# A change to a kernel

A Trainium2 kernel in raw Bass. Each change is traced through the code before it is run; then its result is given, and at the end why.

## The inputs

From the reference program:

~~~python
D_MODEL = 1024
BATCH = 1
SEQ = 128
DEPTH = 2
DEC_BATCH = 1
DEC_SEQ = 256
PAST_LEN = 128
GRID_W = 64
N_EVEN = (DEPTH + 1) // 2
N_ODD = DEPTH // 2
CHUNK = 128
Q_BLOCK = 128
RET_HEADS = 4
RET_DK = 128
RET_DV = 128
ML_HEADS = 4
ML_DK = 128
ML_DV = 128
GQA_HEADS = 8
GQA_KV_HEADS = 2
GQA_HD = 64
DIFF_HEADS = 4
DIFF_DH = 64
ROPE_THETA = 10000.0
PEER_HEADS = 8
N_KEYS = 128
N_EXPERTS = N_KEYS * N_KEYS
PK_DIM = 256
PK_TOPK = 16
PEER_BLOCK = 128
N_MOD = 6
ALPHA = (2 * DEPTH) ** 0.25
BETA = (8 * DEPTH) ** -0.25
LN_EPS = 1e-5
RMS_EPS = 1e-6
EVEN_WIDTHS = (RET_HEADS * RET_DK, RET_HEADS * RET_DK, RET_HEADS * RET_DV, RET_HEADS * RET_DV,
               ML_HEADS * ML_DK, ML_HEADS * ML_DK, ML_HEADS * ML_DV, ML_HEADS * ML_DV, 4 * ML_HEADS)
EVEN_IN = sum(EVEN_WIDTHS)
EVEN_MIX = RET_HEADS * RET_DV + ML_HEADS * ML_DV
ODD_IN = sum(ODD_WIDTHS)
ODD_MIX = GQA_HEADS * GQA_HD + DIFF_HEADS * 2 * DIFF_DH
~~~

The reference program's inputs, by name, type and shape:

~~~text
x_prompt: float32 [1, 128, 1024]
x_sample: float32 [1, 256, 1024]
state_ret: float32 [1, 1, 2, 4, 128, 128]
state_mlstm_C: float32 [1, 1, 2, 4, 128, 128]
state_mlstm_n: float32 [1, 1, 2, 4, 128]
state_mlstm_m: float32 [1, 1, 2, 4]
cache_gqa_k: float32 [1, 1, 128, 2, 64]
cache_gqa_v: float32 [1, 1, 128, 2, 64]
cache_diff_k: float32 [1, 1, 128, 4, 2, 64]
cache_diff_v: float32 [1, 1, 128, 4, 128]
c: float32 [1, 1024]
c_ctx: float32 [1024]
ada_w: float32 [2, 1024, 6144]
ada_b: float32 [2, 6144]
ln_g: float32 [2, 2, 1024]
ln_b: float32 [2, 2, 1024]
even_w_in: float32 [1, 1024, 4112]
even_b_gate: float32 [1, 16]
ret_decay_logit: float32 [1, 2, 4]
ret_gn_g: float32 [1, 512]
ml_gn_g: float32 [1, 512]
even_w_out: float32 [1, 1024, 1024]
odd_w_in: float32 [1, 1024, 2304]
q_norm_g: float32 [1, 64]
k_norm_g: float32 [1, 64]
diff_lambda: float32 [1, 4, 64]
diff_subln_g: float32 [1, 128]
odd_w_out: float32 [1, 1024, 1024]
peer_w_q: float32 [2, 1024, 2048]
peer_sub_keys: float32 [2, 2, 128, 128]
peer_u: float32 [2, 16384, 1024]
peer_v: float32 [2, 16384, 1024]
~~~

## The kernel

This version passes the check below. Parts that the changes do not touch are left out, as marked.

~~~python
from contextlib import ExitStack
import math
import numpy as np
import concourse.bass as bass
from concourse import mybir
from concourse.alu_op_type import AluOpType as ALU
F32 = mybir.dt.float32
F32R = mybir.dt.float32r
BF16 = mybir.dt.bfloat16
F16 = mybir.dt.float16
U32 = mybir.dt.uint32
ACT = mybir.ActivationFunctionType
AX = mybir.AxisListType.X
P = 128
D = 1024
KB = D // P
TT = 3
T = TT * P
DEPTH = 2
N_MOD = 6
H = 4
HW = H * P
GQ_HEADS, KV_HEADS, HD = 8, 2, 64
# ... lines 24 to 27 left out
CH = 512
# ... lines 29 to 40 left out
COND = (0, 1, 1)
C_IDENT, C_IOTA, C_KEEPF, C_KEEPB, C_RELF, C_RELB = (P * n for n in range(6))
# ... lines 43 to 47 left out
class Steps:
    def __init__(self, eng, sem):
        self.eng, self.sem, self.n = eng, sem, 0
    def mark(self, ins):
        self.n += 1
        ins.then_inc(self.sem, 1)
    def wait(self):
        self.eng.wait_ge(self.sem, self.n)
# ... lines 56 to 58 left out
def build(nc, I, O):
# ... lines 60 to 69 left out
    def sb(st, name, shape, dt=F32):
        return st.enter_context(nc.sbuf_tensor(unique(name), shape, dt))
    def ps(st, name, shape, dt=F32):
        return st.enter_context(nc.psum_tensor(unique(name), shape, dt))
    def sem(st, name):
        s = nc.alloc_semaphore(unique(name))
        taken_sems.append(s)
        return s
    with top:
        X = sb(top, "X", [P, TT, D])
        CST = sb(top, "CST", [P, C_ALL])
        MOD = sb(top, "MOD", [P, DEPTH, N_MOD * KB, 2])
        CT = sb(top, "cond_t", [P, KB, 2])
        CTZ = sb(top, "cond_slots", [P, KB, 14])
        B = sb(top, "ada_b_t", [P, DEPTH * N_MOD * KB])
        GATE = sb(top, "GATE", [P, 2, D])
        LNC = sb(top, "ln_cols", [P, 2, DEPTH * 2, KB])
        FOLD = sb(top, "ln_fold", [P, 2, KB, 2])
        ROOM = -(-nc.sbuf_base // 32) * 32
        WD = nc.dram_tensor("spread_gates", [P, TD // TG, N_KEYS, TG], F32).ap()
        ident = CST[:, C_IDENT:C_IDENT + P]
# ... lines 91 to 104 left out
        def part_columns(pe, PM, ROW, PICK, row, part, turned):
            to = PM[:, part * 16:part * 16 + 16].rearrange("p (q c j) -> p c q j", q=4, c=2)
# ... lines 107 to 122 left out
        def even_project(first_ada, HT, HH, HL, W, w_in, QKT, RV, RG, MVA, MO, LI, FF, RT, rows, KR, MHR, MLR):
            DT, QD, KD, CD = RT
# ... lines 125 to 128 left out
            with ExitStack() as st:
# ... lines 130 to 139 left out
                SG = sb(st, "sigmoid", [P, 2, EVEN_CH])
# ... lines 141 to 145 left out
                E = sb(st, "cond_e", [P, KB, 2])
# ... lines 147 to 153 left out
                SU = EX[:, :, :].rearrange("p (d h) e -> p d h e", d=2)
# ... lines 155 to 157 left out
                QF = cols[:, 11 * P:15 * P].rearrange("p (d t l) -> p d t l", d=2, t=2)
# ... lines 159 to 167 left out
                PM = ps(st, "mod_ps", [P, N_MOD * KB * 2])
                PJ = ps(st, "proj_ps", [P, 4, CH])
# ... lines 170 to 185 left out
                    sem(st, n) for n in ("x_turned", "x_taken", "first_mod_made", "ht_made", "h_split"))
                aw_used, row_ready, turned, rows_zero, pick_made, gate_mod, cols_made, gate_rows, gate_taken = (
# ... lines 188 to 228 left out
                def _(pool):
                    pool.memset(GW[:, :, :], 0.0).then_inc(zeroed, 1)
                    pool.memset(GB[:, :], 0.0).then_inc(zeroed, 1)
                    pool.memset(MVA[:, :, :, P:P + 1], 1.0).then_inc(ones_done, 1)
                    pool.wait_ge(zeroed, 2)
                    pool.wait_ge(first_used, FIRST - 1)
                    for kind, at in enumerate((0, 64, 32, 96)):
                        pool.dma_start(GW[:, :, at:at + H], I["even_w_gate"][kind]).then_inc(gate_in, 16)
                        pool.dma_start(GB[at:at + H, :], I["even_b_gate"][kind]).then_inc(gate_in, 16)
                    pool.wait_ge(ones_done, 1)
                    pool.wait_ge(gates_done, 1)
                    pool.memset(M0[:, :], 0.0).then_inc(rows_zeroed, 1)
                    pool.memset(ONE[:, :], 1.0).then_inc(rows_zeroed, 1)
                    pool.memset(MM[:, :], 0.0).then_inc(rows_zeroed, 1)
                    pool.memset(BB[:, :], 0.0).then_inc(rows_zeroed, 1)
                    pool.memset(SM[:, :, :], 0.0).then_inc(rows_zeroed, 1)
                    pool.wait_ge(rows_zeroed, 5)
                    for d in range(2):
                        pool.dma_start(M0[32 * d:32 * d + H, :], I["state_m"][d]).then_inc(m_in, 16)
                    pool.wait_ge(gate_mod, 1)
                    pool.tensor_copy(COLS[:, :, :, :], MOD[:, 0, 2 * KB:3 * KB, :].unsqueeze(3).broadcast_to([P, KB, 2, P])).then_inc(cols_made, 1)
# ... lines 250 to 415 left out
                def _(act):
# ... lines 417 to 429 left out
                    def k_decayed(h):
# ... lines 431 to 435 left out
                        for i, (t, d) in enumerate(KINDS):
                            ins = act.activation(KR[:, i, :], PJ[:, 3, t * P:(t + 1) * P], ACT.Copy, scale=KD[:, d * H + h:d * H + h + 1])
# ... lines 438 to 452 left out
                    for g in range(PAIRS):
                        act.wait_ge(mod_made, g + 1)
                        for kb in (2 * g, 2 * g + 1):
                            act.wait_ge(xt_taken, kb + 1)
                            for c, at in enumerate((slice(0, P), slice(P, T))):
                                ins = act.activation(HT[:, kb, at], HT[:, kb, at], ACT.Identity, scale=MOD[:, 0, KB + kb, c:c + 1],
                                                     bias=MOD[:, 0, kb, c:c + 1])
# ... lines 460 to 473 left out
                    for n in range(NCH):
                        for i in range(items(n + 1) - items(n)):
                            item = items(n) + i
                            act.wait_ge(item_done, item + 1)
                            if n < NT:
                                act.activation(QKT[:, item, :], PJ[:, item % 4, 0:T], ACT.Copy,
                                               scale=P ** -0.5 if item // 4 % 2 else 1.0).then_inc(item_taken, 1)
# ... lines 481 to 546 left out
                def _(dve):
# ... lines 548 to 575 left out
                    def ret_decays(h):
# ... lines 577 to 581 left out
                        for d in range(2):
                            ins = dve.tensor_tensor(QF[:, d, :, :], QKT[:, h, P:T].rearrange("p (t l) -> p t l", t=2),
                                                    QD[:, d * H + h:d * H + h + 1, :].broadcast_to([P, 2, P]), ALU.mult)
                        ins.then_inc(q_dec, 1)
                    def ret_take(h):
# ... lines 587 to 590 left out
                        for d in range(2):
                            ins = dve.scalar_tensor_tensor(SU[:, d, h, :], S0[:, d, h, :], CD[:, d * H + h:d * H + h + 1],
# ... lines 593 to 644 left out
                    dve.tensor_reduce(PICK[:, :], ident.rearrange("p (j c) -> p c j", j=4), AX, ALU.add).then_inc(pick_made, 1)
                    for kb in range(KB):
                        dve.wait_ge(xt_done, kb + 1)
                        dve.tensor_copy(HT[:, kb, :], PJ[:, kb % 4, 0:T]).then_inc(xt_taken, 1)
# ... lines 649 to 653 left out
                    mods, sums = parts(MOD[:, 0, 0:2 * KB, :]), parts(PM[:, 0:4 * KB].rearrange("p (c j) -> p c j", j=2))
                    bias = B[:, 0:2 * KB].rearrange("p (a k) -> p a k", a=2)
                    for g in range(PAIRS):
# ... lines 657 to 661 left out
                        for kb in (2 * g, 2 * g + 1):
                            dve.wait_ge(ht_made, kb + 1)
                            v.seq(dve.tensor_copy(HH[:, kb, :], HT[:, kb, :]))
                            dve.tensor_tensor(HL[:, kb, :], HT[:, kb, :], HH[:, kb, :].bitcast(F32), ALU.subtract).then_inc(h_split, 1)
                        if g == 0:
                            low_part(1)
                    for n in range(NCH):
# ... lines 669 to 698 left out
                        if n == 6:
# ... lines 700 to 703 left out
                            v.wait()
# ... lines 705 to 709 left out
                        if n == 5:
                            dve.wait_ge(turned, 1)
# ... lines 712 to 714 left out
                    dve.wait_ge(turned, REST // 4)
# ... lines 716 to 722 left out
        def norm_apply(act, t, S, root_in, root_out, scaled, normed):
            act.wait_ge(root_in, t + 1)
            act.activation(S[2][:, t, 2:3], S[2][:, t, 2:3], ACT.Sqrt).then_inc(root_out, 1)
            act.wait_ge(scaled, t + 1)
            for half in range(2):
                x = X[:, t, half * CH:(half + 1) * CH]
                act.activation(x, x, ACT.Identity, scale=S[2][:, t, 2:3], bias=S[2][:, t, 3:4]).then_inc(normed, 1)
        def turn_tile(pe, PO, t, normed, turned):
            for half in range(2):
                pe.wait_ge(normed, 2 * t + half + 1)
                for kb in range(4):
                    at = (4 * half + kb) * P
                    mm = pe.transpose(PO[:, t, half, kb * P:(kb + 1) * P], X[:, t, at:at + P], ident)
                mm.then_inc(turned, 1)
        def fold_tile(act, PO, HT, t, turned, taken, halves=1):
            c = COND[t]
            for half in range(halves):
                act.wait_ge(turned, 2 * t + half + 1)
                for kb in range(4):
                    ins = act.activation(HT[:, t, 4 * half + kb, :], PO[:, t, half, kb * P:(kb + 1) * P], ACT.Identity,
                                         scale=FOLD[:, 0, 4 * half + kb, c:c + 1], bias=FOLD[:, 1, 4 * half + kb, c:c + 1])
            ins.then_inc(taken, 1)
        def split_tile(dve, v, PO, HT, HH, HL, t, turned, taken):
            at, c = slice(t * P, (t + 1) * P), COND[t]
            dve.wait_ge(turned, 2 * t + 2)
            for kb in range(4, KB):
                v.mark(dve.tensor_scalar(HT[:, t, kb, :], PO[:, t, 1, (kb - 4) * P:(kb - 3) * P], FOLD[:, 0, kb, c:c + 1],
                                         FOLD[:, 1, kb, c:c + 1], ALU.mult, ALU.add))
            v.wait()
# ... lines 752 to 783 stand in the diff
            to = f if stay else x
            v.seq(dve.tensor_tensor(f, f, GATE[:, COND[t], at], ALU.mult))
            v.seq(dve.scalar_tensor_tensor(to, x, ALPHA, f, ALU.mult, ALU.add))
            v.seq(dve.bn_stats(S[1][:, half, :], to))
        def norm_root(dve, v, t, S, root_in):
            v.seq(dve.bn_aggr(S[2][:, t, 0:2], S[1][:, :, :].rearrange("p a b -> p (a b)")))
            dve.tensor_scalar_add(S[2][:, t, 2:3], S[2][:, t, 1:2], LN_EPS).then_inc(root_in, 1)
        def norm_scale(dve, v, t, S, root_out, scaled):
            dve.wait_ge(root_out, t + 1)
            v.seq(dve.reciprocal(S[2][:, t, 2:3], S[2][:, t, 2:3]))
            dve.tensor_scalar(S[2][:, t, 3:4], S[2][:, t, 0:1], S[2][:, t, 2:3], -1.0, ALU.mult, ALU.mult).then_inc(scaled, 1)
            dve.wait_ge(scaled, t + 1)
        def restore_x(pool, LN, row_in, step, done):
            pool.wait_ge(row_in, 32)
            for t in range(TT):
                pool.tensor_tensor(X[:, t, :], X[:, t, :], LN[:, 0, :], ALU.mult).then_inc(step, 1)
                pool.wait_ge(step, t + 1)
# ... lines 801 to 812 stand in the diff
                ML = nc.alloc_sbuf_tensor_at(unique("mix_lo"), [P, TT, KB, P], F32R, offset=at)[:, :, :, :]
                WHC = sb(st, "w_out_hi", [P, 4, CH], F32R)[:, :, :]
                WL = nc.alloc_sbuf_tensor_at(unique("w_out_lo"), [P, 2, KB, CH], F32R, offset=w_at)[:, :, :, :]
# ... lines 816 to 821 left out
                PF = ps(st, "f_ps", [P, TT, 2, CH])
                normed, x_turned, x_taken, scaled = (sem(st, n) for n in ("normed", "x_turned", "x_taken", "scaled"))
                (row_in, v_step, root_in, root_out, hr_in, hr_out, mix_ready, turned, mix_hi, taken, w_hi, w_lo, ret_first, ret_done, f_done) = (
                    sem(st, n) for n in ("rows_in", "v_step", "root_in", "root_out", "hr_in", "hr_out", "mix_ready", "turned", "mix_hi_ready",
                                         "taken", "w_hi_ready", "w_lo_ready", "ret_first_done", "ret_done", "f_done"))
# ... lines 827 to 833 left out
                def _(sp):
                    load_ahead(sp, ahead)
                    sp.wait_ge(ret_done, 1)
                    load_ahead(sp, behind)
                @block.tensor
                def _(pe):
                    def turn_mix(t):
                        pe.wait_ge(mix_ready, t + 1)
                        if t >= 2:
                            pe.wait_ge(taken, t - 1)
                        for h in range(H):
                            mm = pe.transpose(PT[:, t % 2, h * P:(h + 1) * P], MIX[:, t, h, :], ident)
                        mm.then_inc(turned, 1)
                    def products(t, n, k):
                        if t == 0 and k % 2 == 0:
                            pe.wait_ge(w_lo, PIECES.index((n, k)) + 1)
                        to = slice(t * P, (t + 1) * P)
                        hi, lo = (MHR[:, k, to], MLR[:, t, k, :]) if k < H else (MH[:, k - H, to], ML[:, t, k - H, :])
                        for part, (m, w) in enumerate(((hi, high(n, k)), (hi, WL[:, n, k:k + 1, :]), (lo, high(n, k)))):
                            mm = pe.matmul(PF[:, t, n, :], m, w.rearrange("p a n -> p (a n)"),
                                           start=(k == 0 and part == 0), stop=(k == KB - 1 and part == 2), skip_group_check=True)
                        return mm
                    def first_products():
                        to = slice(0, P)
                        for part, (m, w) in enumerate(((MHR[:, :, to], WH[0, 0]), (MLR[:, 0], WH[0, 0]), (MHR[:, :, to], WL[:, 0]))):
                            for k in range(H):
                                if part == 2 and k % 2 == 0:
                                    pe.wait_ge(w_lo, PIECES.index((0, k)) + 1)
                                pe.matmul(PF[:, 0, 0, :], m[:, k, :], w[:, k, :], start=(k == 0 and part == 0), stop=False, skip_group_check=True)
                    for n in range(2):
                        for t in range(TT):
                            if (n, t) == (0, 0):
                                first_products()
                                continue
                            for k in range(H):
                                mm = products(t, n, k)
# ... lines 870 to 894 stand in the diff
                        n, k = PIECES[p]
                        if (n, k) == (1, 4):
                            act.wait_ge(ret_first, 1)
                        act.activation(high(n, k, 2), W[:, n, k:k + 2, :], ACT.Copy).then_inc(w_hi, 1)
                    def head_root(t):
                        act.wait_ge(hr_in, t + 1)
                        r = HR[:, t * H:(t + 1) * H]
                        act.activation(r, r, ACT.Sqrt).then_inc(hr_out, 1)
                    def mix_high(t):
                        act.wait_ge(turned, t + 1)
# ... lines 905 to 919 left out
                    act.wait_ge(wq_in[0], 16)
                    for b in range(2):
                        act.activation(WQH[:, b], WQ[:, 0, :, b * P:(b + 1) * P], ACT.Copy).then_inc(first_w, 1)
# ... lines 923 to 938 stand in the diff
                    def w_low(p):
                        n, k = PIECES[p]
                        if p >= MADE:
                            dve.wait_ge(w_hi, p - MADE + 1)
                        dve.tensor_tensor(WL[:, n, k:k + 2, :], W[:, n, k:k + 2, :], high(n, k, 2).bitcast(F32), ALU.subtract).then_inc(w_lo, 1)
                    def head_norm(t):
# ... lines 945 to 947 left out
                        v.wait()
                        for h in range(H):
                            v.mark(dve.bn_aggr(HM[:, a + h, :], HS[:, a + h, :]))
                        v.wait()
# ... lines 952 to 954 left out
                        for h in range(H):
                            m = MIX[:, t, h, :]
                            v.mark(dve.tensor_scalar(m, m, HM[:, a + h, 0:1], HR[:, a + h:a + h + 1], ALU.subtract, ALU.mult))
                        v.wait()
                        dve.wait_ge(row_in, 16)
                        m = MIX[:, t, :, :].rearrange("p h e -> p (h e)")
                        dve.tensor_tensor(m, m, GN[:, :], ALU.mult).then_inc(mix_ready, 1)
                    def mix_low(t):
# ... lines 963 to 968 stand in the diff
                    w_low(2)
                    w_low(3)
# ... lines 971 to 974 left out
                    w_low(6)
                    w_low(7)
# ... lines 977 to 1001 stand in the diff
                ML = nc.alloc_sbuf_tensor_at(unique("mix_lo"), [P, TT, KB, P], F32R, offset=at)[:, :, :, :]
                WH = [nc.alloc_sbuf_tensor_at(unique("w_out_hi"), [P, 4, CH], F32R, offset=ROOM + o)[:, :, :] for o in (160256, 168448)]
# ... lines 1004 to 1007 left out
                PF = ps(st, "f_ps", [P, TT, 2, CH])
                normed, x_turned, x_taken, scaled = (sem(st, n) for n in ("normed", "x_turned", "x_taken", "scaled"))
                (v_step, root_in, root_out, turned, mix_hi, taken, w_hi, w_lo, f_done) = (
                    sem(st, n) for n in ("v_step", "root_in", "root_out", "turned", "mix_hi_ready", "taken", "w_hi_ready", "w_lo_ready",
                                         "f_done"))
# ... lines 1013 to 1020 left out
                def _(sp):
                    load_ahead(sp, ahead)
                    sp.wait_ge(turned, 2 * TT)
                    load_ahead(sp, behind)
                @block.tensor
                def _(pe):
                    def turn_mix(n):
                        t, half = divmod(n, 2)
                        if n >= 2:
                            pe.wait_ge(taken, n - 1)
                        for k in range(4):
                            mm = pe.transpose(PT[:, n % 2, k * P:(k + 1) * P], MIX[:, t, 4 * half + k, :], ident)
                        mm.then_inc(turned, 1)
                    def first_products():
                        to = slice(0, P)
# ... lines 1036 to 1040 left out
                        for half in range(2):
# ... lines 1042 to 1044 left out
                            pe.wait_ge(taken, 1)
                            for k in range(2 * half, 2 * half + 2):
                                pe.matmul(PF[:, 0, 0, :], ML[:, 0, k, :], high(0, k).rearrange("p a n -> p (a n)"), start=False, stop=False)
                    def products(t, n, k):
                        if t == 0 and k % 2 == 0:
                            pe.wait_ge(w_lo, (n * KB + k) // 2 + 1)
                        for part, (m, w) in enumerate(((MH[:, k, t * P:(t + 1) * P], high(n, k)), (MH[:, k, t * P:(t + 1) * P], low(n, k)),
                                                       (ML[:, t, k, :], high(n, k)))):
                            mm = pe.matmul(PF[:, t, n, :], m, w.rearrange("p a n -> p (a n)"),
                                           start=(k == 0 and part == 0), stop=(k == KB - 1 and part == 2))
                        return mm
                    turn_mix(0)
                    turn_mix(1)
                    for t in range(TT):
                        for half in range(2):
                            if (t, half) == (0, 0):
                                first_products()
                            else:
                                pe.wait_ge(taken, 2 * t + half + 1)
                                for k in range(4 * half, 4 * half + 4):
                                    mm = products(t, 0, k)
                            if half == 1:
                                mm.then_inc(f_half, 1)
                            if t + 1 < TT:
                                turn_mix(2 * t + 2 + half)
# ... lines 1070 to 1085 stand in the diff
                        n, k = divmod(2 * p, KB)
                        if p == 0:
                            act.wait_ge(w_in, 32)
                        if p == 6:
                            act.wait_ge(f_half, TT)
                        act.activation(high(n, k, 2), W[:, n, k:k + 2, :], ACT.Copy).then_inc(w_hi, 1)
                    def mix_high(n):
                        t, half = divmod(n, 2)
                        act.wait_ge(turned, n + 1)
# ... lines 1095 to 1110 left out
                    act.wait_ge(wq_in[0], 16)
                    for b in range(2):
                        act.activation(WQH[:, b], WQ[:, 0, :, b * P:(b + 1) * P], ACT.Copy).then_inc(first_w, 1)
# ... lines 1114 to 1129 stand in the diff
                    def w_low(p):
                        n, k = divmod(2 * p, KB)
                        dve.wait_ge(w_hi, p + 1)
                        dve.tensor_tensor(low(n, k, 2), W[:, n, k:k + 2, :], high(n, k, 2).bitcast(F32), ALU.subtract).then_inc(w_lo, 1)
                    def mix_low(n):
                        t, half = divmod(n, 2)
# ... lines 1136 to 1141 stand in the diff
                    mix_low(1)
                    w_low(2)
                    w_low(3)
# ... lines 1145 to 1148 left out
                    w_low(5)
                    mix_low(5)
                    w_low(6)
# ... lines 1152 to 1169 stand in the diff
            def at(self, name, offset, shape, dt=F32):
                n = math.prod(shape[1:]) * (2 if dt in (BF16, F16) else 4)
                assert offset % 32 == 0 and offset + n <= self.size, (name, offset, n, self.size)
                return nc.alloc_sbuf_tensor_at(unique(name), shape, dt, offset=self.base + offset)[(slice(None),) * len(shape)]
# ... lines 1174 to 1178 left out
        def hidden_products(pe, PH_, UH, UL, HH, HL, n, uh, ul, g_done, h_done):
# ... lines 1180 to 1184 left out
            for k in range(KB):
                for part, (u, x) in enumerate(((UH, HH), (UH, HL), (UL, HH))):
                    mm = pe.matmul(PH_[:, b, 0:T], u[:, b, k * P:(k + 1) * P], x[:, k, :],
                                   start=(k == 0 and part == 0), stop=(k == KB - 1 and part == 2))
            mm.then_inc(h_done, 1)
        def peer_front(l, M, shared, rows, ada):
            (HH, HL, U, UH, UL, HG, V0, W0, PH_, HD, u_in, uh, ul, h_done, g_done, w0_in, WQ, KEY, wq_in, key_in, hg_out, WQH, PQ) = shared
            PICK0, IDIG, IDXV, IDXG, ACT0 = rows
            with ExitStack() as st:
# ... lines 1194 to 1221 left out
                R = M.at("second_gated", M.phase + 12288, [P, 3, 2, 16, P], F16)
# ... lines 1223 to 1237 left out
                PS = ps(early, "score_ps", [P, CH])
                if ada is not None:
# ... lines 1240 to 1243 left out
                    PM = ps(early, "mod_ps", [P, N_MOD * KB * 2])
# ... lines 1245 to 1298 left out
                def _(pool):
                    restore_x(pool, LN, ln_in, x_step, x_back)
                    if ada is not None:
                        pool.wait_ge(aw_used, PIECES)
                    pool.tensor_copy(COLS[:, :, :, :], MOD[:, l, 5 * KB:6 * KB, :].unsqueeze(3).broadcast_to([P, KB, 2, P])).then_inc(cols_made, 1)
                    pool.wait_ge(cols_made, 1)
# ... lines 1305 to 1509 left out
                def _(dve):
# ... lines 1511 to 1572 left out
                    def key_sums(t, c):
                        ins = dve.tensor_reduce(GS[:, t, 1 + c, :], EQ[:, :, :], AX, ALU.add)
# ... lines 1575 to 1611 left out
                    def one_hots(h):
# ... lines 1613 to 1622 left out
                        for part, g in enumerate((G1, G2)):
                            ins = dve.tensor_tensor(pairs(R[:, h % 3, part]), pairs(R[:, h % 3, 1]), each(g), ALU.mult)
# ... lines 1625 to 1696 left out
        def peer_experts(l, M, shared, rows, out, behind, follow):
            (HH, HL, U, UH, UL, HG, V0, W0, PH_, HD, u_in, uh, ul, h_done, g_done, w0_in, WQ, KEY, wq_in, key_in, hg_out, WQH, PQ) = shared
            PICK0, IDIG, IDXV, IDXG, ACT0 = rows
            with ExitStack() as st:
# ... lines 1701 to 1707 left out
                S = (None, M.at("ln_stats", M.phase + 71616, [P, 2, 6]), M.at("ln_moments", M.phase + 71680, [P, TT, 4]))
# ... lines 1709 to 1716 left out
                HT = M.at("next_ht", M.phase, [P, TT, KB, P])
                if out is None:
                    NHH, NHL, OW, ow_in, OWH, OWL, Z = follow
                    ow_hi, ow_lo, h_hi, h_ready, first_done, first_taken = (sem(st, n) for n in (
                        "odd_w_hi_ready", "odd_w_lo_ready", "next_h_hi", "next_h_ready", "first_odd_done", "first_odd_taken"))
                V, W = (V0, V1), (W0, W1)
                PO = ps(st, "out_ps", [P, TT, 2, CH])
# ... lines 1724 to 1730 left out
                x_ready, x_step, x_last, f_half = sem(st, "x_ready"), sem(st, "x_step"), sem(st, "x_last"), sem(st, "f_half_done")
# ... lines 1732 to 1738 left out
                SET = 2
# ... lines 1740 to 1805 left out
                def _(pe):
# ... lines 1807 to 1814 left out
                    def row_sums(s):
                        groups = range(SET * s, SET * s + SET)
# ... lines 1817 to 2072 left out
        def peer_buffers(l):
            M = Map(ROOM, nc.sbuf_usable_end - ROOM)
# ... lines 2075 to 2077 left out
            HG = M.at("hidden_ring", 0, [P, 2, 4, T])
            HH = M.at("h_hi", 12288, [P, KB, T], F32R)
            HL = M.at("h_lo", 24576, [P, KB, T], F32R)
            U = tuple(M.at(f"u_slot{n}", M.u + 16384 * n, [P, JC, KB * P]) for n in range(2))
            WQ = M.at("peer_wq", M.wq, [P, 2, KB, 256])
            KEY = M.at("keys_t", M.wq + 16384, [P, 2, N_KEYS])
# ... lines 2084 to 2089 left out
            WQH = M.at("wq_hi", M.wq_hi, [P, 2, KB, P], F32R)
            UH = M.at("u_hi", M.u + 32768, [P, 2, KB * P], F32R)
            with ExitStack() as banks:
                PH_ = ps(banks, "hidden_ps", [P, 2, CH])
                PQ = ps(banks, "q_ps", [P, 2, CH])
            return M, HH, HL, U, HG, WQ, KEY, u_in, wq_in, key_in, WQH, UH, PH_, PQ, wq, u, key
        def peer(l, buffers, out=None, behind=(), follow=None):
            with ExitStack() as st:
                M, HH, HL, U, HG, WQ, KEY, u_in, wq_in, key_in, WQH, UH, PH_, PQ = buffers[:14]
# ... lines 2099 to 2102 left out
                HD = nc.dram_tensor(unique("hidden"), [P, N_KEYS // 4, 4, T], F32).ap()
# ... lines 2104 to 2114 left out
        def odd_project(HH, HL, W, w_in, WH, WL, Z, GS, LN, COLS, ctx):
            with ExitStack() as st:
# ... lines 2117 to 2123 left out
                MS = sb(st, "mean_square", [P, TT, NN])
                RO = sb(st, "rotated", [P, 4, ROPE_HEADS, 32])
                assert nc.sbuf_base <= ROOM + ODD_SPLIT
                PJ = ps(st, "proj_ps", [P, 4, CH])
# ... lines 2128 to 2132 left out
                g_in, done, taken, v_step, root_in, root_out, rows_ready, out_st = (
# ... lines 2134 to 2136 left out
                def _(sp):
                    sp.dma_start(LN[:, 0, :], spread(I["ln_g"][0, 1:2, :], D)).then_inc(ln_in, 16)
                    sp.dma_start(LN[:, 1, :], spread(I["ln_b"][0, 1:2, :], D)).then_inc(ln_in, 16)
                    for n in range(READY_LOW + SLOTS, NCH):
                        sp.wait_ge(w_lo, 2 * (n - SLOTS - READY_LOW) + 2)
                        sp.dma_start(W[n % SLOTS], I["odd_w"][n]).then_inc(w_in[n % SLOTS], 16)
                    sp.dma_start(CK[:, 0, :], I["cache_gk"]).then_inc(c_in, 16)
                    for g in range(2):
                        sp.dma_start(CK[:, 1, g * HD:(g + 1) * HD], I["cache_gk"][:, (1 - g) * HD:(2 - g) * HD]).then_inc(c_in, 16)
                    sp.dma_start(CK[:, 2:6, :].rearrange("p b n -> p (b n)"), I["cache_dk"]).then_inc(c_in, 16)
                    sp.dma_start(CV[:, 0:P], I["cache_gv"]).then_inc(c_in, 16)
                    sp.dma_start(CV[:, P:5 * P], I["cache_dv"]).then_inc(c_in, 16)
                    sp.dma_start(LB[:, :], spread(I["diff_lambda"], 4 * HD)).then_inc(l_in, 16)
                    sp.dma_start(SG[:, :], spread(I["diff_subln_g"], P)).then_inc(l_in, 16)
                    sp.wait_ge(rows_ready, 1)
                    sp.wait_ge(taken, TT * (NCH - 1) + 1 - TAKEN)
                    sp.dma_start(O["new_gk"], Z[:, 0, 512:640]).then_inc(out_st, 16)
                    sp.dma_start(O["new_dk"], Z[:, 0, 1152:1664]).then_inc(out_st, 16)
                    sp.dma_start(O["new_gv"], Z[:, 0, 1664:1792]).then_inc(out_st, 16)
                    sp.dma_start(O["new_dv"], Z[:, 0, 1792:2304]).then_inc(out_st, 16)
                    sp.wait_ge(out_st, 64)
                @block.gpsimd
                def _(pool):
                    pool.tensor_copy(COLS[:, :, :, :], MOD[:, 1, 2 * KB:3 * KB, :].unsqueeze(3).broadcast_to([P, KB, 2, P])).then_inc(cols_made, 1)
                    restore_x(pool, LN, ln_in, x_step, x_back)
                    pool.wait_ge(cols_made, 1)
# ... lines 2163 to 2213 left out
                def _(dve):
# ... lines 2215 to 2237 left out
                    def rotate():
                        dve.wait_ge(taken, TT * ROPE_CH - TAKEN)
                        for t in range(TT):
# ... lines 2241 to 2252 left out
                            for g in range(2):
                                ins = dve.tensor_copy(GS[:, t, g * HD:(g + 1) * HD], Z[:, t, 512 + (1 - g) * HD:512 + (2 - g) * HD])
# ... lines 2255 to 2269 left out
        def attend(Z, GS, MIX, ctx, ahead):
            with ExitStack() as st:
# ... lines 2272 to 2274 left out
                E = sb(st, "exp_s", [P, 2, 2, 3 * P])
# ... lines 2276 to 2303 left out
                def _(sp):
                    load_ahead(sp, ahead)
# ... lines 2306 to 2494 left out
                def _(sp):
                    sp.dma_start(C0[:, :, :, :], I["state_mlstm"]).then_inc(s_in, 16)
                    load_ahead(sp, ahead)
                    sp.dma_start(O["new_m"][0], NM[0:H, P - 1:P]).then_inc(out_st, 16)
                    sp.dma_start(O["new_m"][1], NM[32:32 + H, 0:1]).then_inc(out_st, 16)
                    sp.wait_ge(nc_taken, H)
                    sp.dma_start(O["new_mlstm"], NC[:, :, :, :]).then_inc(out_st, 16)
                    sp.wait_ge(out_st, 48)
# ... lines 2503 to 2599 left out
                def _(pool):
                    for n, (t, d) in enumerate(scale_in):
                        pool.wait_ge(q_exp, n + 1)
                        q = QS[:, t - 1, d, :, :]
                        pool.tensor_tensor(q, q, QKT[:, 2 * H:3 * H, t * P:(t + 1) * P], ALU.mult).then_inc(q_ready, 1)
                    for n in range(N):
                        t, h = divmod(n, H)
                        pool.wait_ge(num_taken, n + 1)
                        pool.tensor_tensor(MIX[:, t, h, :], HB[:, n % 4, :], MO[:, t, h * P:(h + 1) * P], ALU.mult).then_inc(mixed, 1)
                    pool.wait_ge(mixed, N)
# ... lines 2610 to 2680 left out
            HT = sb(ev, "HT", [P, KB, T])
# ... lines 2682 to 2713 left out
                HH = sb(pr, "h_hi", [P, KB, T], F32R)
                HL = sb(pr, "h_lo", [P, KB, T], F32R)
# ... lines 2716 to 2730 left out
        next_h = tuple(nc.alloc_sbuf_tensor_at(unique(n), [P, KB, T], F32R, offset=ROOM + o)[:, :, :] for n, o in (("h_hi", 12288), ("h_lo", 24576)))
# ... lines 2732 to 2781 left out
        at = pos[t * P:(t + 1) * P]
# ... lines 2783 to 2842 left out
    I = {n: nc.dram_tensor(f"in_{n}", v.shape, mybir.dt.from_np(v.dtype), kind="ExternalInput").ap()
         for n, v in arrays.items()}
# ... lines 2845 to 2853 left out
~~~

## The check

Each version is built for the chip and then run in the instruction-level simulator with its race detector on. The run must end, and the outputs must be finite and agree with the reference within bounds. A version can fail by a data race, a semaphore race, a deadlock, NaN or inf, wrong values, a read of memory that it has not written, or a refusal by the build. The simulator fills memory that was never written with NaN and refuses most reads of bytes that still belong to an earlier tile. The race detector takes semaphore waits and drains, with what follows from them, as order. Queue order serves between TensorE's matmuls and transposes, except in the row-tile case below; on another engine it does not order a compute instruction's write after an earlier compute instruction's read, whatever the distance. It also counts as data races, when nothing orders them, two engines on one PSUM bank and 32-partition quadrant, reads included; two matmuls from different row tiles of one tiling mode into one bank and quadrant; and two Pool instructions in which different Q7 cores both read or both write the same 16 partitions, the cores being counted from each operand's start partition. A wait on an engine's compute instruction covers its earlier compute instructions. Most reads of SBUF or PSUM bytes last written under another tensor's name are refused, padding included.

## Change 1, to the kernel above

~~~diff
--- before.py
+++ after.py
@@ -752,32 +752,13 @@
             dve.wait_ge(taken, t + 1)
             v.seq(dve.tensor_copy(HH[:, :, at], HT[:, t, :, :]))
             v.seq(dve.tensor_tensor(HL[:, :, at], HT[:, t, :, :], HH[:, :, at].bitcast(F32), ALU.subtract))
-        def high_tile(act, HT, HH, t, taken, h_hi):
-            act.wait_ge(taken, t + 1)
-            act.activation(HH[:, :, t * P:(t + 1) * P], HT[:, t, :, :], ACT.Copy).then_inc(h_hi, 1)
-        def low_tile(dve, HT, HH, HL, t, h_hi, h_lo):
-            at = slice(t * P, (t + 1) * P)
-            dve.wait_ge(h_hi, t + 1)
-            dve.tensor_tensor(HL[:, :, at], HT[:, t, :, :], HH[:, :, at].bitcast(F32), ALU.subtract).then_inc(h_lo, 1)
         def front_groups(PQ, PH_, WQH, UH):
             return ([(PQ[:, b, :], WQH[:, b]) for b in range(2)]
                     + [(PH_[:, b, :], UH[:, b, :].rearrange("p (k n) -> p k n", k=KB)) for b in range(2)])
-        def first_parts(pe, to, w, h):
-            for k in range(KB):
-                pe.matmul(to[:, 0:T], w[:, k, :], h[:, k, :], start=(k == 0), stop=False, skip_group_check=True)
         def last_parts(pe, to, w, h, last):
             for k in range(KB):
                 mm = pe.matmul(to[:, 0:T], w[:, k, :], h[:, k, :], start=False, stop=(last and k == KB - 1), skip_group_check=True)
             return mm
-        def fold_high_tile(dve, v, PO, HT, HH, t, turned, taken, h_hi):
-            at, c = slice(t * P, (t + 1) * P), COND[t]
-            dve.wait_ge(turned, 2 * t + 2)
-            for kb in range(4, KB):
-                v.mark(dve.tensor_scalar(HT[:, t, kb, :], PO[:, t, 1, (kb - 4) * P:(kb - 3) * P], FOLD[:, 0, kb, c:c + 1],
-                                         FOLD[:, 1, kb, c:c + 1], ALU.mult, ALU.add))
-            v.wait()
-            dve.wait_ge(taken, t + 1)
-            dve.tensor_copy(HH[:, :, at], HT[:, t, :, :]).then_inc(h_hi, 1)
         def norm_half(dve, v, f, t, half, S, stay=False):
             at = slice(half * CH, (half + 1) * CH)
             x = X[:, t, at]
@@ -801,12 +782,79 @@
                 pool.tensor_tensor(X[:, t, :], X[:, t, :], LN[:, 1, :], ALU.add).then_inc(done, 1)
             pool.wait_ge(done, TT)
         def norm_tiles(st):
-            return (sb(st, "ln_tmp", [P, D]), sb(st, "ln_stats", [P, 2, 6]), sb(st, "ln_moments", [P, TT, 4]))
+            return (sb(st, "ln_tmp", [P, D]), sb(st, "ln_stats", [P, TT, 2, 6]), sb(st, "ln_moments", [P, TT, 4]))
+        def of_tile(S, t):
+            return (S[0], S[1][:, t], S[2])
+        HALF_KB = KB // 2
+        def fold_half(eng, PO, to, t, half):
+            c = COND[t]
+            for i in range(HALF_KB):
+                kb = HALF_KB * half + i
+                x, scale, bias = PO[:, t, half, i * P:(i + 1) * P], FOLD[:, 0, kb, c:c + 1], FOLD[:, 1, kb, c:c + 1]
+                if half == 0:
+                    ins = eng.activation(to[:, kb, :], x, ACT.Identity, scale=scale, bias=bias)
+                else:
+                    ins = eng.tensor_scalar(to[:, kb, :], x, scale, bias, ALU.mult, ALU.add)
+            return ins
+        def tail_act(act, PF, HT, HH, S, root_in, root_out, scaled, normed, x_turned, x_taken, half_taken, h_hi_rest):
+            norm_apply(act, 0, S, root_in, root_out, scaled, normed)
+            fold_tile(act, PF, HT, 0, x_turned, x_taken, 2)
+            norm_apply(act, 1, S, root_in, root_out, scaled, normed)
+            act.wait_ge(x_turned, 3)
+            fold_half(act, PF, HT[:, 1], 1, 0).then_inc(x_taken, 1)
+            act.wait_ge(x_taken, 2)
+            act.activation(HH[:, 0:HALF_KB, P:2 * P], HT[:, 1, 0:HALF_KB, :], ACT.Copy).then_inc(h_hi_rest, 1)
+            act.wait_ge(root_in, TT)
+            act.activation(S[2][:, 2, 2:3], S[2][:, 2, 2:3], ACT.Sqrt).then_inc(root_out, 1)
+            act.wait_ge(scaled, TT)
+            x = X[:, 2, 0:CH]
+            act.activation(x, x, ACT.Identity, scale=S[2][:, 2, 2:3], bias=S[2][:, 2, 3:4]).then_inc(normed, 1)
+            act.wait_ge(x_turned, 5)
+            fold_half(act, PF, HH[:, :, 2 * P:T], 2, 0).then_inc(h_hi_rest, 1)
+            act.wait_ge(half_taken, 1)
+            act.activation(HH[:, HALF_KB:KB, P:2 * P], HT[:, 1, HALF_KB:KB, :], ACT.Copy).then_inc(h_hi_rest, 1)
+            fold_half(act, PF, HT[:, 2], 2, 0).then_inc(x_taken, 1)
+            act.wait_ge(x_taken, 3)
+        def tail_low(pool, HT, HH, HL, h_hi, h_hi_rest, h_lo):
+            for t, ready, n in ((0, h_hi, 1), (1, h_hi_rest, 4)):
+                at = slice(t * P, (t + 1) * P)
+                pool.wait_ge(ready, n)
+                pool.tensor_tensor(HL[:, :, at], HT[:, t, :, :], HH[:, :, at].bitcast(F32), ALU.subtract).then_inc(h_lo, 1)
+        def tail_high(dve, HT, HH, x_taken, h_hi):
+            dve.wait_ge(x_taken, 1)
+            dve.tensor_copy(HH[:, :, 0:P], HT[:, 0, :, :]).then_inc(h_hi, 1)
+        def tail_dve(dve, v, PF, HT, HH, HL, S, root_in, root_out, scaled, x_turned, x_taken, half_taken, h_hi_rest, h_lo):
+            norm_root(dve, v, 2, of_tile(S, 2), root_in)
+            norm_scale(dve, v, 2, S, root_out, scaled)
+            x = X[:, 2, CH:D]
+            dve.tensor_scalar(x, x, S[2][:, 2, 2:3], S[2][:, 2, 3:4], ALU.mult, ALU.add).then_inc(scaled, 1)
+            dve.wait_ge(x_turned, 4)
+            fold_half(dve, PF, HT[:, 1], 1, 1).then_inc(half_taken, 1)
+            dve.wait_ge(x_turned, 6)
+            fold_half(dve, PF, HH[:, :, 2 * P:T], 2, 1).then_inc(h_hi_rest, 1)
+            fold_half(dve, PF, HT[:, 2], 2, 1).then_inc(half_taken, 1)
+            dve.wait_ge(x_taken, 3)
+            dve.wait_ge(half_taken, 2)
+            dve.wait_ge(h_hi_rest, 4)
+            dve.tensor_tensor(HL[:, :, 2 * P:T], HT[:, 2, :, :], HH[:, :, 2 * P:T].bitcast(F32), ALU.subtract).then_inc(h_lo, 1)
+            dve.wait_ge(h_lo, TT)
+        def tail_turn(pe, PF, normed, scaled, x_turned):
+            for half in range(2):
+                pe.wait_ge(*((scaled, TT + 1) if half else (normed, 5)))
+                for kb in range(HALF_KB):
+                    at = (HALF_KB * half + kb) * P
+                    mm = pe.transpose(PF[:, 2, half, kb * P:(kb + 1) * P], X[:, 2, at:at + P], ident)
+                mm.then_inc(x_turned, 1)
+        def tail_products(pe, groups, HH, tiles):
+            at = slice(tiles[0] * P, (tiles[-1] + 1) * P)
+            for to, w in groups:
+                for k in range(KB):
+                    pe.matmul(to[:, at], w[:, k, :], HH[:, k, at], start=(tiles[0] == 0 and k == 0), stop=False, skip_group_check=True)
         def out_project_even(MIX, MH, MHR, MLR, WHA, WHB, W, w_at, l, HH, HL, ahead, behind, follow):
             WQ, wq_in, WQH, U, u_in, UH, PH_, PQ = follow
             with ExitStack() as st:
-                first_w, h_hi, h_hi_last, h_lo, f_half = (
-                    sem(st, n) for n in ("first_w_ready", "h_hi_ready", "h_hi_last_ready", "h_lo_ready", "f_half_done"))
+                first_w, h_hi, h_hi_rest, h_lo, f_half, half_taken = (
+                    sem(st, n) for n in ("first_w_ready", "h_hi_ready", "h_hi_rest_ready", "h_lo_ready", "f_half_done", "half_taken"))
                 S = norm_tiles(st)
                 at = -(-nc.sbuf_base // 32) * 32
                 HT = sb(st, "next_ht", [P, TT, KB, P])
@@ -870,25 +918,23 @@
                             if (n, t) in ((1, 0), (1, 2)):
                                 turn_mix(t // 2)
                         mm.then_inc((ret_first, ret_done)[n], 1)
-                    for t in range(TT):
+                    for t, n in ((0, 0), (0, 1), (1, 0), (2, 0), (1, 1), (2, 1)):
                         pe.wait_ge(taken, t + 1)
-                        for n in range(2):
-                            for k in range(H, KB):
-                                mm = products(t, n, k)
-                                if t == TT - 1 and n == 0 and k == H + 1:
-                                    turn_tile(pe, PF, 0, normed, x_turned)
-                            if n == 0:
-                                mm.then_inc(f_half, 1)
-                        mm.then_inc(f_done, 1)
-                        if t == 0:
+                        for k in range(H, KB):
+                            mm = products(t, n, k)
+                            if (t, n, k) == (TT - 1, 1, H):
+                                turn_tile(pe, PF, 0, normed, x_turned)
+                        mm.then_inc((f_half, f_done)[n], 1)
+                        if (t, n) == (0, 1):
                             turn_mix(2)
-                    for t in range(1, TT):
-                        turn_tile(pe, PF, t, normed, x_turned)
+                    turn_tile(pe, PF, 1, normed, x_turned)
+                    groups = front_groups(PQ, PH_, WQH, UH)
                     pe.wait_ge(first_w, 4)
-                    pe.wait_ge(h_hi, 2)
-                    pe.wait_ge(h_hi_last, 1)
-                    for to, w in front_groups(PQ, PH_, WQH, UH):
-                        first_parts(pe, to, w, HH)
+                    pe.wait_ge(h_hi, 1)
+                    tail_products(pe, groups, HH, (0,))
+                    tail_turn(pe, PF, normed, scaled, x_turned)
+                    pe.wait_ge(h_hi_rest, 4)
+                    tail_products(pe, groups, HH, (1, 2))
                 @block.scalar
                 def _(act):
                     def w_high(p):
@@ -923,16 +969,11 @@
                     act.wait_ge(u_in[0], 16)
                     for b in range(2):
                         act.activation(UH[:, b, :], U[0][:, b, :], ACT.Copy).then_inc(first_w, 1)
-                    norm_apply(act, 0, S, root_in, root_out, scaled, normed)
-                    fold_tile(act, PF, HT, 0, x_turned, x_taken, 2)
-                    norm_apply(act, 1, S, root_in, root_out, scaled, normed)
-                    high_tile(act, HT, HH, 0, x_taken, h_hi)
-                    fold_tile(act, PF, HT, 1, x_turned, x_taken, 2)
-                    norm_apply(act, 2, S, root_in, root_out, scaled, normed)
-                    high_tile(act, HT, HH, 1, x_taken, h_hi)
-                    fold_tile(act, PF, HT, 2, x_turned, x_taken)
-                    act.wait_ge(h_hi, 2)
+                    tail_act(act, PF, HT, HH, S, root_in, root_out, scaled, normed, x_turned, x_taken, half_taken, h_hi_rest)
                     act.wait_ge(first_w, 4)
+                @block.gpsimd
+                def _(pool):
+                    tail_low(pool, HT, HH, HL, h_hi, h_hi_rest, h_lo)
                 @block.vector
                 def _(dve):
                     v = Steps(dve, v_step)
@@ -963,6 +1004,12 @@
                         dve.wait_ge(mix_hi, t + 1)
                         dve.tensor_tensor(ML[:, t, 0:H, :], PT[:, t % 2, :].rearrange("p (k l) -> p k l", k=H),
                                           MH[:, :, t * P:(t + 1) * P].bitcast(F32), ALU.subtract).then_inc(taken, 1)
+                    def sums(t, half):
+                        dve.wait_ge((f_half, f_done)[half], t + 1)
+                        norm_half(dve, v, PF[:, t, half, :], t, half, of_tile(S, t))
+                    def norm(t):
+                        norm_root(dve, v, t, of_tile(S, t), root_in)
+                        norm_scale(dve, v, t, S, root_out, scaled)
                     w_low(0)
                     w_low(1)
                     head_norm(0)
@@ -977,25 +1024,22 @@
                     head_norm(2)
                     mix_low(1)
                     fold_norm(dve, v, l, 3, 2 * l)
+                    sums(0, 0)
                     mix_low(2)
-                    for t in range(TT):
-                        for half in range(2):
-                            dve.wait_ge((f_half, f_done)[half], t + 1)
-                            norm_half(dve, v, PF[:, t, half, :], t, half, S)
-                        norm_root(dve, v, t, S, root_in)
-                        norm_scale(dve, v, t, S, root_out, scaled)
-                    low_tile(dve, HT, HH, HL, 0, h_hi, h_lo)
-                    fold_high_tile(dve, v, PF, HT, HH, TT - 1, x_turned, x_taken, h_hi_last)
-                    low_tile(dve, HT, HH, HL, 1, h_hi, h_lo)
-                    at = slice((TT - 1) * P, TT * P)
-                    dve.wait_ge(h_hi_last, 1)
-                    dve.tensor_tensor(HL[:, :, at], HT[:, TT - 1, :, :], HH[:, :, at].bitcast(F32), ALU.subtract).then_inc(h_lo, 1)
-                    dve.wait_ge(h_lo, TT)
+                    sums(0, 1)
+                    norm(0)
+                    sums(1, 0)
+                    sums(2, 0)
+                    sums(1, 1)
+                    norm(1)
+                    tail_high(dve, HT, HH, x_taken, h_hi)
+                    sums(2, 1)
+                    tail_dve(dve, v, PF, HT, HH, HL, S, root_in, root_out, scaled, x_turned, x_taken, half_taken, h_hi_rest, h_lo)
         def out_project_split(MIX, MH, W, w_at, w_in, l, HH, HL, ahead, behind, follow):
             WQ, wq_in, WQH, U, u_in, UH, PH_, PQ = follow
             with ExitStack() as st:
-                first_w, h_hi, h_hi_last, h_lo, f_half = (
-                    sem(st, n) for n in ("first_w_ready", "h_hi_ready", "h_hi_last_ready", "h_lo_ready", "f_half_done"))
+                first_w, h_hi, h_hi_rest, h_lo, f_half, half_taken = (
+                    sem(st, n) for n in ("first_w_ready", "h_hi_ready", "h_hi_rest_ready", "h_lo_ready", "f_half_done", "half_taken"))
                 S = norm_tiles(st)
                 at = -(-nc.sbuf_base // 32) * 32
                 HT = sb(st, "next_ht", [P, TT, KB, P])
@@ -1070,16 +1114,17 @@
                     for t in range(TT):
                         for k in range(KB):
                             mm = products(t, 1, k)
-                            if t == TT - 1 and k == 3:
+                            if t == TT - 1 and k == 0:
                                 turn_tile(pe, PF, 0, normed, x_turned)
                         mm.then_inc(f_done, 1)
-                    for t in range(1, TT):
-                        turn_tile(pe, PF, t, normed, x_turned)
+                    turn_tile(pe, PF, 1, normed, x_turned)
+                    groups = front_groups(PQ, PH_, WQH, UH)
                     pe.wait_ge(first_w, 4)
-                    pe.wait_ge(h_hi, 2)
-                    pe.wait_ge(h_hi_last, 1)
-                    for to, w in front_groups(PQ, PH_, WQH, UH):
-                        first_parts(pe, to, w, HH)
+                    pe.wait_ge(h_hi, 1)
+                    tail_products(pe, groups, HH, (0,))
+                    tail_turn(pe, PF, normed, scaled, x_turned)
+                    pe.wait_ge(h_hi_rest, 4)
+                    tail_products(pe, groups, HH, (1, 2))
                 @block.scalar
                 def _(act):
                     def w_high(p):
@@ -1114,16 +1159,11 @@
                     act.wait_ge(u_in[0], 16)
                     for b in range(2):
                         act.activation(UH[:, b, :], U[0][:, b, :], ACT.Copy).then_inc(first_w, 1)
-                    norm_apply(act, 0, S, root_in, root_out, scaled, normed)
-                    fold_tile(act, PF, HT, 0, x_turned, x_taken, 2)
-                    norm_apply(act, 1, S, root_in, root_out, scaled, normed)
-                    high_tile(act, HT, HH, 0, x_taken, h_hi)
-                    fold_tile(act, PF, HT, 1, x_turned, x_taken, 2)
-                    norm_apply(act, 2, S, root_in, root_out, scaled, normed)
-                    high_tile(act, HT, HH, 1, x_taken, h_hi)
-                    fold_tile(act, PF, HT, 2, x_turned, x_taken)
-                    act.wait_ge(h_hi, 2)
+                    tail_act(act, PF, HT, HH, S, root_in, root_out, scaled, normed, x_turned, x_taken, half_taken, h_hi_rest)
                     act.wait_ge(first_w, 4)
+                @block.gpsimd
+                def _(pool):
+                    tail_low(pool, HT, HH, HL, h_hi, h_hi_rest, h_lo)
                 @block.vector
                 def _(dve):
                     v = Steps(dve, v_step)
@@ -1136,6 +1176,12 @@
                         dve.wait_ge(mix_hi, n + 1)
                         dve.tensor_tensor(ML[:, t, 4 * half:4 * half + 4, :], PT[:, n % 2, :].rearrange("p (k l) -> p k l", k=4),
                                           MH[:, 4 * half:4 * half + 4, t * P:(t + 1) * P].bitcast(F32), ALU.subtract).then_inc(taken, 1)
+                    def sums(t, half):
+                        dve.wait_ge((f_half, f_done)[half], t + 1)
+                        norm_half(dve, v, PF[:, t, half, :], t, half, of_tile(S, t))
+                    def norm(t):
+                        norm_root(dve, v, t, of_tile(S, t), root_in)
+                        norm_scale(dve, v, t, S, root_out, scaled)
                     w_low(0)
                     mix_low(0)
                     w_low(1)
@@ -1152,18 +1198,13 @@
                     w_low(7)
                     fold_norm(dve, v, l, 3, 2 * l)
                     for t in range(TT):
-                        for half in range(2):
-                            dve.wait_ge((f_half, f_done)[half], t + 1)
-                            norm_half(dve, v, PF[:, t, half, :], t, half, S)
-                        norm_root(dve, v, t, S, root_in)
-                        norm_scale(dve, v, t, S, root_out, scaled)
-                    low_tile(dve, HT, HH, HL, 0, h_hi, h_lo)
-                    fold_high_tile(dve, v, PF, HT, HH, TT - 1, x_turned, x_taken, h_hi_last)
-                    low_tile(dve, HT, HH, HL, 1, h_hi, h_lo)
-                    at = slice((TT - 1) * P, TT * P)
-                    dve.wait_ge(h_hi_last, 1)
-                    dve.tensor_tensor(HL[:, :, at], HT[:, TT - 1, :, :], HH[:, :, at].bitcast(F32), ALU.subtract).then_inc(h_lo, 1)
-                    dve.wait_ge(h_lo, TT)
+                        sums(t, 0)
+                    for t in range(TT - 1):
+                        sums(t, 1)
+                        norm(t)
+                    tail_high(dve, HT, HH, x_taken, h_hi)
+                    sums(2, 1)
+                    tail_dve(dve, v, PF, HT, HH, HL, S, root_in, root_out, scaled, x_turned, x_taken, half_taken, h_hi_rest, h_lo)
         class Map:
             def __init__(self, base, size):
                 self.base, self.size = base, size
~~~

### Trace

1. Hunks in order.
   - Helpers: `high_tile`, `low_tile`, `first_parts` and `fold_high_tile` go.
   - `norm_tiles` makes `ln_stats` `[P, TT, 2, 6]`; `of_tile` slices it. `fold_half` and the `tail_*` helpers arrive, touching X, PF, HT, HH, HL and the banks of PQ and PH_.
   - Even and split semaphores: `h_hi_last` gives way to `h_hi_rest` and `half_taken`.
   - Even PE: products go (0,0), (0,1), (1,0), (2,0), (1,1), (2,1) as (t, n). `turn_tile(0)` moves into (2,1,k=4), and the tail is split by tile.
   - Even ACT calls `tail_act`, a Pool block runs `tail_low`, and DVE gets `sums`, `norm` and a new order.
   - Split: the same tail; `turn_tile(0)` moves to k=0 of t=2, n=1.

2. Shapes. `S[1][:, t]` is `[P,2,6]`, so `S[1][:, half, :]` and the `"p a b -> p (a b)"` rearrange still fit. Statistics of tiles 1 and 2 now interleave, and each has its own 12 floats, so `sums(2, 0)` between `sums(1, 0)` and `sums(1, 1)` destroys nothing. Growth is 96 bytes, a multiple of 32. The fixed offsets near it and the total are left out, so no sum can be formed.

3. Even PE counts. `(f_half, f_done)[n]` gives f_half 1, 2, 3 for (0,0), (1,0), (2,0), and f_done 1, 2, 3 for (0,1), (1,1), (2,1). `sums(t, half)` waits for t+1 of the matching one. Each count names the right bank of PF. The w_lo waits occur only for t=0, in the order n=0 then n=1, as before.

4. Could `sums(0, 0)` ahead of `mix_low(2)` block DVE? It needs f_half 1, hence taken 1 and the low pieces of n=0. `w_low(6)` and `w_low(7)` precede it. PE then does (0,1) and `turn_mix(2)`, which needs mix_ready 3 (from `head_norm(2)`, earlier on DVE) and taken 1. `mix_low(2)` follows. PE's (1,0) needs taken 2, from `mix_low(1)`, earlier too. No cycle.

5. Even middle. DVE's `norm(0)` gives root_in 1. ACT returns root_out 1, DVE raises scaled to 1, ACT raises normed to 2. PE reaches (2,1,4) without needing anything from DVE after taken 3, then transposes tile 0 for x_turned 2. Meanwhile `norm(1)` waits for root_out 2, and ACT stands in `fold_tile(0)` until x_turned 2. PE is free to supply it. Then x_taken is 1, `tail_high` gives h_hi 1, and `sums(2, 1)` waits for f_done 3, which PE gives before `turn_tile(1)`.

6. Tail counts. Norm_apply of 0 and 1 makes normed 4. ACT folds half 0 of tile 1 after x_turned 3 (x_taken 2) and copies it to HH (h_hi_rest). DVE's root_in 3 lets ACT take the root; scaled 3 lets ACT normalize half 0 of X tile 2, normed 5; DVE's half makes scaled 4. `tail_turn` waits for exactly `(normed, 5)` and `(scaled, TT + 1)`, giving x_turned 5 and 6. DVE waits for x_turned 4 before half_taken 1, so ACT's `wait_ge(half_taken, 1)` is served. h_hi_rest gets three increments from ACT and one from DVE: total 4, and all its waits ask for 4. h_lo gets two from Pool and one from DVE, with its one wait at 3. Mixed producers meet only waits at the full total, so no smaller sum can be confused. The tail ends.

7. Split deadlock check. DVE first waits for f_half 3, then f_done 1 and `norm(0)`. At t=2, n=1, k=0 PE has already given f_half 3 and f_done 2, and needs normed 2. ACT's last high pieces wait for f_half 3, already given. It closes in the same way.

8. Bytes of ML under HT. ML and HT share `at`, with the same shape. HT[:, 0] is written after x_turned 1. In even, all tile 0 products precede (2,1,4); in split, both n of tile 0 precede t=2, n=1. HT[:, 1] and HT[:, 2] come after x_turned 3 or later, when every product is done. TensorE matmuls complete in program order, so the increments cover those reads.

9. Banks of PF. PE, ACT and DVE share PF, one bank per (t, half). Folds of half 0 belong to ACT and of half 1 to DVE, in separate banks. PE transposes into (2,0) after normed 5, which follows DVE's last use through scaled 3. (2,1) follows scaled 4. ACT reads (1,0) while DVE reads (1,1): separate banks.

10. Do PQ and PH_ overlap a bank still in use? They come from `banks`, closed at once, so they alias the four lowest free banks. PT and the six banks of PF fill eight; the line after PF is already the semaphores, so PT appears to be allocated among the omitted lines before PF. That puts PT in 0 and 1, PF tile 0 in 2 and 3, tiles 1 and 2 in 4 to 7. The early tile 0 products then need only PT and PF[0] finished: taken at its last value for PT, and x_taken 1 → h_hi 1 → `pe.wait_ge(h_hi, 1)` for PF[0]. The opposite allocation order would hit tile 1 while it is being folded; the deciding line is left out.

11. Written bits. Each of four banks gets `start=True` only at tile 0, k=0. By the Trainium skill's PSUM page that clears bits of the whole 2 KiB bank on the written quadrants. The tile 1 and 2 columns then begin with `start=False` on clear bits and overwrite, even with stale PT or PF bytes there. Intervening transposes go to tile 2's banks only. Columns 128:384 therefore hold right sums.

12. HH and HL reads. Pool's tile 0 subtraction follows h_hi 1, behind x_taken 1. Tile 1 waits for h_hi_rest 4: both ACT copies plus, through half_taken 1, DVE's HT half. DVE's tile 2 waits for x_taken 3, half_taken 2 and h_hi_rest 4, its own writes included. HH of tile 2 is folded directly with F32R output while HT gets the same expression in F32, so HT − HH is the low part. ACT's copy of `HH[:, HALF_KB:KB, P:2 * P]` follows half_taken 1. PE reads only columns 0:P meanwhile.

13. When does HL first get written? Formerly DVE did so after f_done 3; now Pool may write HL tile 0 while (2,1) products run. Were HL to alias WL or MH, that would race. HL lies at ROOM+24576 for 12288 bytes, beside HH, whose tile 0 could already be written during the (2,1) products in the old order. The other placements are left out, so this stays open but unsupported.

14. Operand legality. Pool reads and writes SBUF only, with both inputs and output starting at partition 0, and no PSUM. DVE `tensor_scalar` takes one PSUM input and `[P,1]` scalars. DVE's X half reads S[2] after `dve.wait_ge(scaled, t + 1)`. Both engines read the root and shift columns, which none rewrites. Nothing illegal appears.

15. Weighing. Counts, order and values close. The riskiest new access is the tile 0 `tail_products` write into aliased banks, closed by `pe.wait_ge(h_hi, 1)` given PT below PF; next is Pool's early HL write, resting on unseen placement. A race would be the likeliest failure. The forecast is that the version passes.

Verdict before the run: it passes the check (chance of passing: 75 in 100).

### Result

The version passed the check. It also gave the right result on a Trainium2 chip.

## Why change 1 passed

A near version failed with a semaphore race:

~~~text
SemaphoreRace: Pool (I-3357) waits for semaphore $108 h_lo_ready_1 >= 2, which can be met by Pool (I-3172) (incremented it to 1), Pool (I-3174) (incremented it to 2) and also by Pool (I-3172) (incremented it to 1), DVE (I-3352) (incremented it to 3): on hardware the wait may pass after either.
~~~

From that version to this one:

~~~diff
--- before.py
+++ after.py
@@ -821,5 +821,4 @@
                 pool.wait_ge(ready, n)
                 pool.tensor_tensor(HL[:, :, at], HT[:, t, :, :], HH[:, :, at].bitcast(F32), ALU.subtract).then_inc(h_lo, 1)
-            pool.wait_ge(h_lo, 2)
         def tail_high(dve, HT, HH, x_taken, h_hi):
             dve.wait_ge(x_taken, 1)
~~~

`h_lo` has two producers. `tail_low` on Pool increments it twice (tiles 0 and 1), and `tail_dve` on DVE increments it once (tile 2). The second Pool subtraction and the DVE subtraction both start behind `h_hi_rest` 4, and nothing orders one before the other.

The only printed wait on this semaphore is `dve.wait_ge(h_lo, TT)`, with TT = 3. Three increments exist, so only all three together can meet it. It also covers Pool's HL writes before the block ends.

The near version differed by one line, `pool.wait_ge(h_lo, 2)` at the end of `tail_low`. Its message says the value 2 can be met by the two Pool increments, or with the DVE increment (I-3352) counted in. The wait could then pass with Pool's tile 1 subtraction unfinished. The rule comes from the message and the check's text: a wait must not be satisfiable with an increment that it does not count and that is ordered neither after the wait nor after the increments it counts.

`h_hi_rest` also has mixed producers, three increments from ACT and one from DVE, and every wait on it asks for 4. `scaled`, `normed`, `x_taken` and `half_taken` each have one producing engine, so their partial counts are unambiguous.

The trace in hindsight. Step 6 decided it: `h_lo` has two Pool increments and one from DVE, with one wait at 3.

Step 9 is false in "Folds of half 0 belong to ACT and of half 1 to DVE": for tile 0, ACT folds both halves through `fold_tile(act, PF, HT, 0, x_turned, x_taken, 2)`. The split holds only for tiles 1 and 2.

Step 10 rested on a guessed PSUM order, and step 13 on unseen placements. The pass settles that the checker finds no conflict there, without confirming the guessed layout. The chip run gave the right result. Step 15 ranked the aliased banks first, while the near version broke on the semaphore that step 6 had closed.

To carry over. When work is moved so that two unordered engines increment one semaphore, list every wait on it and check that each asks for the full total, or that every increment it does not count is ordered after the wait or after the increments it counts; otherwise a wait for one engine's share can be met by the other's increment.
